# A change to a kernel

A Trainium2 kernel in Tile. Each change is traced through the code before it is run; then its result is given, and at the end why.

## The inputs

From the reference program:

~~~python
D_MODEL = 1024
BATCH = 1
SEQ = 256
DEPTH = 2
CTX_LEN = 256
GRID_W = 64
N_MIXERS = 2
FFN_DIM = 2816
N_FOURIER_GROUPS = 4
FOURIER_GROUP_DIM = D_MODEL // N_FOURIER_GROUPS
RET_HEADS = 4
RET_QK_DIM = D_MODEL // RET_HEADS
RET_V_DIM = 2 * D_MODEL // RET_HEADS
RET_QK_TOTAL = RET_HEADS * RET_QK_DIM
RET_V_TOTAL = RET_HEADS * RET_V_DIM
RET_IN_DIM = 2 * RET_QK_TOTAL + 2 * RET_V_TOTAL
RET_CHUNK = 128
ROPE_BASE = 10000.0
N_MOD = 9
NORM_EPS = 1e-6
N_FOURIER_LAYERS = (DEPTH + N_MIXERS - 1) // N_MIXERS
N_RET_LAYERS = DEPTH // N_MIXERS
D_FF = 2816
HG_DK = 128
HG_HEADS = D_MODEL // HG_DK
HG_DV = D_MODEL // HG_HEADS
HG_WK = HG_HEADS * HG_DK
HG_WV = HG_HEADS * HG_DV
HG_CHUNK = 64
ATT_PATTERNS = ((128, 1), (512, 4), (2048, 16))
ATT_GROUPS = 3
ATT_HEADS = 4
ATT_DH = 128
ATT_W = ATT_GROUPS * ATT_HEADS * ATT_DH
ATT_OUT = ATT_HEADS * ATT_DH
ROPE_THETA = 10000.0
EPS = 1e-6
P_IN = sum(SPLIT_SIZES)
_drawn_inputs = setup_inputs
def setup_inputs(seed=0):
    out = dict(first_inputs(seed))
    for name, value in second_inputs(seed + 1).items():
        if name != "x":
            out[name + "_2"] = value
    return out
def setup_inputs(seed=0):
    import zlib
    import numpy as np
    out = dict(_drawn_inputs(seed))
    spreads = {}
    factors = {'ada_b': 2.926,
     'norm_g': 4.055,
     'four_b': 8.0,
     'hgrn_lb_logits_2': 3.436,
     'attn_q_norm_2': 8.0,
     'attn_k_norm_2': 8.0}
    for name, (base, spread) in spreads.items():
        noise = np.random.default_rng([zlib.crc32(name.encode()), seed]).standard_normal(out[name].shape)
        drawn = base * np.exp(spread * noise) if base else spread * noise
        out[name] = __import__('jax').numpy.asarray(drawn.astype(out[name].dtype))
    for name, factor in factors.items():
        out[name] = (out[name] * factor).astype(out[name].dtype)
    return out
~~~

## The kernel

This version passes the check below. Parts that the changes do not touch are left out, as marked.

~~~python
import numpy as np
from collections import deque
from contextlib import ExitStack
import concourse.bass as bass
import concourse.tile as tile
from concourse import mybir
from concourse._compat import with_exitstack
F32 = mybir.dt.float32
F32R = mybir.dt.float32r
I32 = mybir.dt.int32
U8 = mybir.dt.uint8
AF = mybir.ActivationFunctionType
OP = mybir.AluOpType
# ... lines 14 to 16 left out
KT = 8
N1 = 512
N2 = 256
FF = 2816
FT = FF // 128
EPS = 1e-6
NRAW = 4
NSLOT = 44
NMM = 6
VEC = [("c", 8), ("c_ctx", 8), ("ada_b", 144), ("norm_g", 48), ("final_g", 8), ("four_b", 8),
# ... lines 27 to 34 left out
def const_tables():
# ... lines 36 to 49 left out
    row = np.repeat(np.arange(4, dtype=f), 64)
    col = np.tile(np.arange(64, dtype=f), 4)
    a = np.concatenate([row[:, None] * inv, col[:, None] * inv], axis=1).astype(f)
# ... lines 53 to 74 left out
class Ker:
    def __init__(self, tc, I, out, plan):
        self.tc, self.nc, self.I, self.out = tc, tc.nc, I, out
        self.V, self.A, self.T = self.nc.vector, self.nc.scalar, self.nc.tensor
        self.free = deque(range(NSLOT))
        self.where = {}
        self.peak = 0
        self.plan = plan
        self.asked = []
        self.ndma = self.nspl = self.nget = 0
        self.wget, self.wsplit, self.hold = -1, 0, None
        self.rawt, self.splt = {}, {}
        self.bg = deque()
# ... lines 88 to 93 stand in the diff
        self.raw = ctx.enter_context(tc.tile_pool(name="raw", bufs=NRAW))
        self.wsp = ctx.enter_context(tc.tile_pool(name="wsp", bufs=3))
        self.tmpp = ctx.enter_context(tc.tile_pool(name="tmpp", bufs=4))
        self.ar = ctx.enter_context(tc.tile_pool(name="ar", bufs=1))
        self.stp = ctx.enter_context(tc.tile_pool(name="stp", bufs=2))
        self.psp = ctx.enter_context(tc.tile_pool(name="psp", bufs=NMM, space=PSUM))
        self.pax = ctx.enter_context(tc.tile_pool(name="pax", bufs=8 - NMM, space=PSUM))
    def alloc(self, shape, dt=F32):
        i = self.free.popleft()
# ... lines 103 to 107 left out
    def rel(self, *ts):
        for t in ts:
            i, _ = self.where.pop(id(t))
            self.free.append(i)
    def tmp(self, shape, dt=F32):
        return self.tmpp.tile(shape, dt, name="tmp", tag="tmp")
# ... lines 114 to 117 left out
    def _dma(self, i):
        src, raw = self.plan[i]
        t = self.raw.tile([128, 2048], F32, name="raw", tag="raw")
        n = src.shape[1] * src.shape[2]
        v = t[:, :n].rearrange("p (k c) -> p k c", k=src.shape[1])
        self.nc.sync.dma_start(v, src)
        self.rawt[i] = (t, v, n)
    def _split(self, i):
        src, raw = self.plan[i]
        if raw:
# ... lines 128 to 131 left out
        self.A.activation(wh[:, :n], t[:, :n], AF.Copy)
        self.V.tensor_sub(wl[:, :n], t[:, :n], wh[:, :n].bitcast(F32))
        k = src.shape[1]
# ... lines 135 to 147 left out
    def get(self, src, raw=False):
        self.asked.append((src, raw))
        i = self.nget
        self.nget += 1
        if self.plan is None:
            return (self.nc, self.nc) if not raw else self.nc
        assert self.plan[i] == (src, raw) or str(self.plan[i]) == str((src, raw))
        if not raw:
            self.wget += 1
        self.pump()
        if raw:
            return self.rawt.pop(i)[1]
        return self.splt.pop(i)
    def getw(self, w, k0, k1, c0, c1):
        return self.get(w.rearrange("(k p) m -> p k m", p=128)[:, k0:k1, c0:c1])
    def tick(self):
        if self.urgent:
            f = self.urgent.popleft()
# ... lines 166 to 177 stand in the diff
        while self.pend:
            self.pend.popleft()()
    def mm3(self, ps, ah, al, bh, bl, first, last):
        T = self.T
        T.matmul(ps, ah, bh, start=first, stop=False)
        T.matmul(ps, ah, bl, start=False, stop=False)
        T.matmul(ps, al, bh, start=False, stop=last)
    def split_to(self, h, l, src):
        self.A.activation(h, src, AF.Copy)
# ... lines 187 to 197 stand in the diff
            V.scalar_tensor_tensor(y, a, 1.5, y, OP.add, OP.mult)
        return y
class Split:
    def __init__(self, K, nt, n):
        self.K, self.n, self.per = K, n, 512 // n
        self.hs, self.ls = [], []
        self.grow(nt)
    def grow(self, nt):
        K, n = self.K, self.n
        cnt = -(-nt // self.per)
        self.hs += [K.alloc([128, self.per, n], F32R) for _ in range(cnt)]
        self.ls += [K.alloc([128, self.per, n], F32R) for _ in range(cnt)]
    def h(self, k, a=0, b=None):
        return self.hs[k // self.per][:, k % self.per, a:b or self.n]
    def l(self, k, a=0, b=None):
        return self.ls[k // self.per][:, k % self.per, a:b or self.n]
    def rel(self):
        self.K.rel(*[t for t in self.hs + self.ls if t is not None])
# ... lines 216 to 218 left out
class Many:
    def __init__(self, K, nt, n, dt=F32):
        self.K, self.n, self.per = K, n, 512 // n
        cnt = -(-nt // self.per)
        self.ts = [K.alloc([128, self.per, n], dt) for _ in range(cnt)]
    def __call__(self, k, a=0, b=None):
        return self.ts[k // self.per][:, k % self.per, a:b or self.n]
    def rel(self):
        self.K.rel(*self.ts)
# ... lines 228 to 235 left out
LAT, CTX = slice(0, 256), slice(256, 512)
STREAM = (LAT, CTX)
class Model(Ker):
    def consts(self):
        nc, V = self.nc, self.V
        self.vec = self.cst.tile([128, NVEC], F32, name="vec")
        nc.scalar.dma_start(self.vec, self.I["vecs"])
        self.ident = self.cst.tile([128, 128], F32, name="ident")
        nc.scalar.dma_start(self.ident, self.I["ident"])
        self.x = self.cst.tile([128, KT, N1], F32, name="x")
        self.ada_begin()
        xv = self.I["xT"].rearrange("(k p) t -> p k t", p=128)
        nc.scalar.dma_start(self.x[:, :, LAT], xv[:, :, LAT])
# ... lines 249 to 253 left out
        self.rb = self.cst.tile([128, N2], F32, name="rb")
        self.sqs = self.cst.tile([128, N1], F32, name="sqs")
        self.mod = self.cst.tile([128, 72, 2], F32, name="mod")
        self.ca = self.cst.tile([128, 24, 2], F32, name="ca")
# ... lines 258 to 263 left out
    def v(self, name, off=0, n=8):
        return self.vec[:, VOFF[name] + off:VOFF[name] + off + n]
    def ada_first(self, ch):
        V, A, T = self.V, self.A, self.T
        w = self.I["ada_n"].rearrange("(k p) m -> p k m", p=128)
        pa = self.aux([128, 256])
        for k in range(0, KT, 2):
            r = self.get(w[:, k:k + 2, ch * D:(ch + 1) * D], raw=True)
# ... lines 272 to 276 left out
        sb = self.tmp([128, 256])
        A.activation(sb, pa, AF.Copy)
# ... lines 279 to 281 left out
        bias = self.v("ada_b", 8 * ch).rearrange("p (j i) -> p i j", i=2)
        m = self.mod[:, 8 * ch:8 * ch + 8, :].rearrange("p (j i) s -> p i j s", i=2)
        for s in range(2):
            src = pt.rearrange("p i (j q) -> p i j q", j=4)[:, :, :, s]
            V.tensor_tensor(m[:, :, :, s], src, bias, OP.add)
        self.ada_use(0, ch)
    def ada_use(self, l, ch):
        V = self.V
        g = ch // 3
        if ch % 3 == 1:
            ng = self.v("norm_g", 24 * l + 8 * g)
            for s in range(2):
                V.scalar_tensor_tensor(self.ca[:, 8 * g:8 * g + 8, s], self.mod[:, 8 * ch:8 * ch + 8, s],
                                       1.0, ng, OP.add, OP.mult)
        if ch in (2, 8):
            V.tensor_scalar(self.cm[:, (ch // 8) * 8:(ch // 8) * 8 + 8, :],
                            self.mod[:, 8 * ch:8 * ch + 8, :], 0.5, None, OP.mult)
    def ada_begin(self):
        self.cb = []
        for n in ("c", "c_ctx"):
            t = [self.alloc([128, 512]) for _ in range(2)]
            src = self.I[n + "_row"]
            for i in range(2):
                self.nc.scalar.dma_start(t[i], bass.AP(tensor=src.tensor, offset=src.offset + 512 * i,
                                                       ap=[[0, 128], [1, 512]])
                                         if self.plan is not None else None)
            self.cb.append(t)
        self.bg.append(lambda: [self.A.activation(t, t, AF.Silu) for tt in self.cb for t in tt])
    def ada_steps(self, l, ch):
# ... lines 311 to 340 stand in the diff
            q = sqs
        else:
            q = self.tmp([128, c.stop - c.start])
        if scale is None:
            self.A.activation(q, src, AF.Square)
# ... lines 346 to 353 stand in the diff
                          start=True, stop=True)
        return pc
    def rstd(self, c):
        return self.rsqrt(self.mean_sq(self.sqs[:, c]), 2)
    def bcast(self, pb, r, n):
# ... lines 359 to 365 stand in the diff
        def one():
            st["r"] = self.rstd(c)
        def tiles(d0, d1):
            def f():
                if d0 == 0:
# ... lines 371 to 388 stand in the diff
            e = slice(128 * m, 128 * m + 128)
            self.mm3(ps, wh[:, k - k0, e], wl[:, k - k0, e], X.h(k - j0, c.start, c.stop),
                     X.l(k - j0, c.start, c.stop), first and k == k0, last and k == k1 - 1)
    def gemm_n(self, ps, u, X, tt, k0=0, k1=KT):
        wh, wl = u
        for k in range(k0, k1):
# ... lines 395 to 401 stand in the diff
            G = Gs[f0] = Split(self, f1 - f0, N1)
            for f in range(f0, f1, 2):
                ug = self.getw(wg, 0, KT, 128 * f, 128 * f + 256)
                pg = [self.mm() for _ in range(2)]
                if f == 0:
                    self.hold = self.wget
                    uu = self.getw(wu, 0, KT, 128 * f, 128 * f + 256)
                    pu = [self.mm() for _ in range(2)]
                    for c in STREAM:
                        for u, p in ((ug, pg), (uu, pu)):
                            for m in range(2):
                                self.gemm_t(p[m][:, c], u, H, m, c, 0, KT, True, True)
# ... lines 414 to 416 left out
                    for m in range(2):
                        self.ffn_act(G, m, pg[m], pu[m], N1)
                    continue
                for m in range(2):
                    self.gemm_t(pg[m], ug, H, m, both, 0, KT, True, True)
                    self.tick()
                uu = self.getw(wu, 0, KT, 128 * f, 128 * f + 256)
                for m in range(2):
                    pu = self.mm()
                    self.gemm_t(pu, uu, H, m, both, 0, KT, True, True)
                    self.ffn_act(G, f - f0 + m, pg[m], pu, N1)
                    self.tick()
            self.flush()
        def down(f0, f1):
            G = Gs[f0]
            ks = ((f0, f0 + 5), (f0 + 5, f1)) if f1 - f0 > 8 else ((f0, f1),)
            for mp in range(4):
                pd = [self.mm() for _ in range(2)]
                for k0, k1 in ks:
                    u = self.getw(wd, k0, k1, 256 * mp, 256 * mp + 256)
                    for m in range(2):
                        self.gemm_t(pd[m], u, G, m, both, k0, k1, k0 == f0, k1 == f1, f0)
                        if k1 == f1:
                            self.resid(2 * mp + m, pd[m], gate, both)
                        self.tick()
            G.rel()
        up(0, 10)
        down(0, 10)
# ... lines 445 to 452 stand in the diff
        for s in range(2):
            e = slice(max(c.start, STREAM[s].start), min(c.stop, STREAM[s].stop))
# ... lines 455 to 479 stand in the diff
        n = N2 + 2 if shift else N2
        cx, c = slice(0, n), slice(0, N2)
        for hi, (f0, f1) in enumerate(self.HALVES):
            G = Split(self, f1 - f0, N2)
            for f in range(f0, f1, 2):
                ug = self.getw(wg, 0, KT, 128 * f, 128 * f + 256)
                pg = [self.mm([128, n]) for _ in range(2)]
                for m in range(2):
                    self.gemm_t(pg[m], ug, X, m, cx, 0, KT, True, True)
                    self.tick()
                uu = self.getw(wu, 0, KT, 128 * f, 128 * f + 256)
                for m in range(2):
                    pu = self.mm([128, n])
                    self.gemm_t(pu, uu, X, m, cx, 0, KT, True, True)
                    self.ffn_act(G, f - f0 + m, pg[m], pu, N2, self.rb, shift)
# ... lines 495 to 497 left out
            self.flush()
            km = (f0 + f1) // 2
            for mp in range(4):
                pd = [self.mm([128, N2]) for _ in range(2)]
                for k0, k1 in ((f0, km), (km, f1)):
                    u = self.getw(wd, k0, k1, 256 * mp, 256 * mp + 256)
                    for m in range(2):
                        self.gemm_t(pd[m], u, G, m, c, k0, k1, k0 == f0, k1 == f1, f0)
# ... lines 506 to 510 left out
            G.rel()
    def ffn_act(self, G, f, pg, pu, n, rb=None, shift=False):
        V, A = self.V, self.A
        sg = self.tmp([128, n])
        g = self.tmp([128, n])
# ... lines 516 to 518 left out
        elif shift:
            b = self.stp.tile([128, 2], F32, name="sh", tag="sh", bufs=4)
# ... lines 521 to 523 left out
            A.activation(sg, sg, AF.Silu, bias=b[:, 0:1])
            V.tensor_mul(g, pu[:, :n], rb)
            V.scalar_tensor_tensor(g, g, b[:, 1:2], sg, OP.add, OP.mult)
# ... lines 527 to 531 left out
        A.activation(G.h(f), g, AF.Copy)
        self.flush()
        self.defer(lambda: V.tensor_sub(G.l(f), g, G.h(f).bitcast(F32)))
    def resid_half(self, d, ps):
        self.V.scalar_tensor_tensor(self.x[:, d, LAT], ps, 0.5, self.x[:, d, LAT], OP.mult, OP.add)
    def dft_load(self):
        nc = self.nc
        r1 = [self.alloc([128, 512]) for _ in range(2)]
        r2 = self.alloc([128, 2, 256])
        for i in range(2):
            nc.scalar.dma_start(r1[i], self.I["dft1"][:, i])
        nc.scalar.dma_start(r2, self.I["dft2"])
        h = [self.alloc([128, 512], F32R) for _ in range(2)]
        l = [self.alloc([128, 512], F32R) for _ in range(2)]
        h2, l2 = self.alloc([128, 2, 256], F32R), self.alloc([128, 2, 256], F32R)
        for i in range(2):
            self.split_to(h[i], l[i], r1[i])
        self.split_to(h2, l2, r2)
        self.rel(*r1, r2)
        self.dft = (h, l, h2, l2)
    def fourier(self, H, g_next):
        V, A, T = self.V, self.A, self.T
        th, tl, sh, sl = self.dft
        Ys = [Split(self, 0, N2) for _ in range(2)]
        steps = [(g, s) for s in range(2) for g in range(4)]
        UV = {}
        def one(g, s):
            uh = [self.alloc([128, 512], F32R) for _ in range(2)]
            ul = [self.alloc([128, 512], F32R) for _ in range(2)]
            for tt in range(2):
                ps = self.mm()
                for dt in range(2):
                    k, c = 2 * g + dt, 256 * s + 128 * tt
                    self.mm3(ps, H.h(k, c, c + 128), H.l(k, c, c + 128), th[dt], tl[dt], dt == 0, dt == 1)
# ... lines 566 to 568 left out
            if s == 1:
                H.rel_k(2 * g)
                H.rel_k(2 * g + 1)
# ... lines 572 to 578 left out
                    c = slice(128 * mt, 128 * mt + 128)
                    e = slice(256 + 128 * mt, 384 + 128 * mt)
                    self.mm3(ps, uh[nt][:, c], ul[nt][:, c], th[nt][:, :256], tl[nt][:, :256], nt == 0, False)
                    self.mm3(ps, uh[nt][:, e], ul[nt][:, e], sh[:, nt], sl[:, nt], False, nt == 1)
                k = 2 * g + mt
                self.split_to(Y.h(k), Y.l(k), ps)
                self.tick()
            self.rel(*uh, *ul)
# ... lines 587 to 592 stand in the diff
        two(*steps[-1])
        h, l, h2, l2 = self.dft
        self.rel(*h, *l, h2, l2)
        w = self.I["four_w"][0]
        gate = lambda d, s: self.mod[:, 40 + d, s:s + 1]
        for i in range(2):
            u = self.getw(w, 0, 4, 512 * i, 512 * i + 512)
            for m in range(4):
                ps = self.mm()
                for s, c in enumerate(STREAM):
                    self.gemm_t(ps[:, c], u, Ys[s], m, LAT, 0, 4, True, True)
                self.resid(4 * i + m, ps, gate, slice(0, N1))
                self.tick()
        def evac(d, ps, c):
            s = c.start // 256
            t = self.tmp([128, 256])
            V.tensor_scalar(t, ps, self.v("four_b", d, 1), gate(d, s), OP.add, OP.mult)
# ... lines 610 to 613 left out
        H = self.by_stream(Shift, 4, w, None, g_next, evac)
        for Y in Ys:
            Y.rel()
        return H
    def ret_prep(self):
        nc, V = self.nc, self.V
        self.rr = [self.alloc([128, 2, 256]) for _ in range(2)]
        for i in range(2):
            nc.scalar.dma_start(self.rr[i], self.I["rrope"][:, 2 * i:2 * i + 2])
        self.dist = self.alloc([128, 2, 256])
        nc.scalar.dma_start(self.dist, self.I["dist"])
        src = self.I["ret_decay"]
        t = self.cst.tile([128, 4, 8], F32, name="dec")
        nc.scalar.dma_start(t[:, 0], bass.AP(tensor=src.tensor, offset=src.offset, ap=[[0, 128], [1, 8]])
                            if self.plan is not None else None)
        V.tensor_scalar(t[:, 1], t[:, 0], -1.0, None, OP.mult)
        V.tensor_tensor(t[:, 2], t[:, 0], t[:, 1], OP.max)
        V.tensor_scalar(t[:, 1], t[:, 2], -1.0, None, OP.mult)
        V.tensor_scalar(t[:, 3], t[:, 2], -256.0, None, OP.mult)
        self.dec = t
    def ret_mask(self, hd):
        V, A = self.V, self.A
# ... lines 636 to 639 left out
        t = self.tmp([128, 2, 256])
        V.tensor_scalar(ml, self.dist, 0.0, nd[:, f], OP.max, OP.mult)
        V.tensor_scalar(t, self.dist, 0.0, pd[:, b], OP.min, OP.mult)
# ... lines 643 to 647 left out
        A.activation(mc, self.dist, AF.Exp, bias=nd256[:, f], scale=nd[:, f])
        t2 = self.tmp([128, 2, 256])
        A.activation(t2, self.dist, AF.Exp, bias=nd256[:, b], scale=pd[:, b])
        V.tensor_add(mc, mc, t2)
        return ml, mc
    def rope(self, dst, ps, ct, st):
        V = self.V
        a, b = self.tmp([128, 2, 256]), self.tmp([128, 2, 256])
# ... lines 656 to 661 left out
    def retention(self, H, after):
        V, A, T = self.V, self.A, self.T
        wi, wo = self.I["ret_w_in"][0], self.I["ret_w_out"][0]
        gate = lambda d, s: self.mod[:, 40 + d, s:s + 1]
        def out_proj(hd, O, last):
            for mp in range(2):
                u = self.getw(wo, 4 * hd, 4 * hd + 4, 512 * mp, 512 * mp + 512)
                for m in range(4):
                    ps = self.mm([128, 256])
                    self.gemm_t(ps, u, O, m, LAT, 0, 4, True, True)
                    self.resid(4 * mp + m, ps, gate, LAT)
# ... lines 673 to 677 left out
        for hd in range(4):
# ... lines 679 to 681 left out
            for m in range(2):
                self.gemm_t(pq[m], uq, H, m, LAT, 0, KT, True, True)
# ... lines 684 to 690 left out
            for q in range(2):
# ... lines 692 to 694 left out
                for m in range(2):
                    ps = self.mm([128, 256])
                    self.gemm_t(ps, ug, H, m, LAT, 0, KT, True, True)
# ... lines 698 to 702 left out
            for m in range(2):
                self.gemm_t(pk[m], uk, H, m, slice(0, N1), 0, KT, True, True)
# ... lines 705 to 708 left out
            for m in range(2):
                A.activation(c32[:, m], pk[m][:, 256:], AF.Copy, scale=1.0 / 16)
# ... lines 711 to 715 left out
            def v_unit(q):
# ... lines 717 to 720 left out
                for tt in range(4):
                    ps = self.mm([128, 256])
                    self.gemm_n(ps, uv, H, tt)
# ... lines 724 to 726 left out
            def y_unit(v):
                vh, vl = v
                y = self.alloc([128, 2, 256])
                for e in range(2):
# ... lines 731 to 736 left out
                    A.activation(y[:, e], ps, AF.Copy)
# ... lines 738 to 742 left out
            for s in range(2):
                for jt in range(2):
# ... lines 745 to 748 left out
                    t = self.tmp([128, 256])
# ... lines 750 to 756 left out
            else:
# ... lines 758 to 760 left out
                H.rel()
# ... lines 762 to 769 left out
    def gnorm(self, yr, sg):
        V, A, T = self.V, self.A, self.T
        O = Split(self, 4, 256)
        st = {}
        def s1():
            sm = self.tmp([128, 256])
# ... lines 776 to 779 left out
        def means(src):
            pc = self.aux([128, 2])
            for i in range(2):
                T.matmul(pc[:, i:i + 1], src[:, 128 * i:128 * i + 128], self.oD[:, 1:2], start=True, stop=True)
            return pc
        def s2():
            mu = self.stp.tile([128, 2], F32, name="mu", tag="mu", bufs=2)
            V.tensor_copy(mu, means(st["sm"]))
            st["mu"] = mu
        def s3():
            pb = self.aux([128, 256])
            self.bcast(pb, st["mu"], 256)
            sq = [self.tmp([128, 2, 256]) for _ in range(2)]
            for i in range(4):
                y = yr[i // 2][:, i % 2]
                V.tensor_sub(y, y, pb)
# ... lines 796 to 803 left out
        def s5():
            pb = self.aux([128, 256])
            self.bcast(pb, st["r"], 256)
            for i in range(4):
                y = yr[i // 2][:, i % 2]
                V.tensor_mul(y, y, pb)
# ... lines 810 to 812 left out
        self.urgent.extend([s2, None, s3, None, None, s4, None, s5])
        return O
    def shifted_begin(self, g):
        self.X = Split(self, KT, N2 + 2)
        self.Xg = lambda d: self.ca[:, 8 * g + d, 0:1]
        for d in range(KT):
            b = self.mod[:, 24 * g + d, 0:1].to_broadcast([128, 2])
            self.A.activation(self.X.h(d, N2), b, AF.Copy)
            self.V.tensor_sub(self.X.l(d, N2), b, self.X.h(d, N2).bitcast(F32))
    def final_begin(self):
        V = self.V
        self.X = Split(self, KT, N2)
        self.fg = self.cst.tile([128, 8], F32, name="fg")
        V.tensor_mul(self.fg, self.v("final_g"), self.v("ffn1_norm_2"))
        self.Xg = lambda d: self.fg[:, d:d + 1]
# ... lines 828 to 834 stand in the diff
        def one():
            pc = self.mean_sq(self.sqs[:, LAT])
            p2 = self.mean_sq(self.sq2)
            st["r1"] = r1 = self.rsqrt(pc, 2)
            t = self.stp.tile([128, 2, 2], F32, name="fr", tag="fr", bufs=1)
            V.tensor_mul(t[:, 0], r1, r1)
            V.tensor_mul(t[:, 0], t[:, 0], p2)
            r2 = self.rsqrt(t[:, 0], 2)
            self.rt = t[:, 1]
            V.tensor_mul(self.rt, r1, r2)
            self.rel(self.sq2)
        def two():
            pb = self.aux([128, N2])
            self.bcast(pb, self.rt, N2)
            self.A.activation(self.rb, pb, AF.Copy)
        def three():
            pb = self.aux([128, N2])
            self.bcast(pb, st["r1"], N2)
            for d in range(KT):
                V.scalar_tensor_tensor(self.x[:, d, LAT], self.x[:, d, LAT], self.v("final_g", d, 1), pb,
                                       OP.mult, OP.mult)
        self.urgent.extend([one, two, three])
        return self.X
    def pre_begin(self, name, l):
        self.X = Split(self, KT, N2)
        self.Xg = lambda d: self.v(name, 8 * l + d, 1)
    def pre(self, d):
# ... lines 862 to 869 stand in the diff
        def two():
            pb = self.aux([128, N2])
            self.bcast(pb, self.rt, N2)
            self.A.activation(self.rb, pb, AF.Copy)
        self.urgent.extend([one, two])
        return self.X
    def b2_consts(self):
        nc, V, A = self.nc, self.V, self.A
        self.arope = self.x[:, 6:8, 256:].rearrange("p c (t d) -> p c t d", t=2)
        nc.scalar.dma_start(self.arope, self.I["arope"])
        self.amask = self.cst.tile([128, 2, 3, 128], F32, name="amask")
        nc.scalar.dma_start(self.amask, self.I["amask"])
# ... lines 882 to 884 left out
        for i in range(2):
            nc.scalar.dma_start(t[i], self.I["hmask"][:, 3 * i:3 * i + 3])
# ... lines 887 to 904 left out
        V.tensor_scalar(self.olb, self.lb, -1.0, 1.0, OP.mult, OP.add)
    COLS = dict(hq=0, hf=1024, hi=2048, hg=3072, aq=4096, ak=5632, av=7168, ga=8704, gb=9728)
    MIX = (("H", 0), ("H", 1), ("A", 0), ("H", 2), ("H", 3), ("A", 1), ("G", 0))
    def unit_t(self, X, n, off):
# ... lines 909 to 911 left out
        for m in range(2):
            self.gemm_t(ps[:, m], u, X, m, LAT, 0, KT, True, True)
# ... lines 914 to 923 left out
    def by_r(self, dst, ps):
        self.V.tensor_tensor(dst, ps, self.rb[:, None, :].to_broadcast([128, 2, 256]), OP.mult)
    def mixer(self, l, X):
        V, A, T, I = self.V, self.A, self.T, self.I
        self.w_in = I["w_in_2"][l]
        self.oa = Split(self, 0, N2)
        self.ob = Split(self, 0, N2)
        gq = [self.alloc([128, 3, 128]) for _ in range(2)]
        for i, n in enumerate(("attn_q_norm_2", "attn_k_norm_2")):
            src = self.I[n][l]
            self.nc.scalar.dma_start(gq[i].rearrange("p g d -> p (g d)"),
                                     bass.AP(tensor=src.tensor, offset=src.offset, ap=[[0, 128], [1, 384]])
                                     if self.plan is not None else None)
        self.gq = gq
        for kind, p in self.MIX:
            if kind == "H":
# ... lines 940 to 942 left out
            else:
                self.rel(*gq)
                sg = [Many(self, KT, N2) for _ in range(2)]
# ... lines 946 to 952 left out
        while self.bg:
            self.tick()
        for mp in range(4):
            u = self.getw(I["w_branch_a_2"][l], 0, KT, 256 * mp, 256 * mp + 256)
            ps = self.mm([128, 2, 256])
            for m in range(2):
                self.gemm_t(ps[:, m], u, self.oa, m, LAT, 0, KT, True, True)
            V.tensor_mul(sg[0].ts[mp], sg[0].ts[mp], ps)
        Mg = Split(self, KT, N2)
        for mq in range(2):
            u = self.getw(I["w_branch_b_2"][l], 0, 4, 512 * mq, 512 * mq + 512)
            for h in range(2):
                ps = self.mm([128, 2, 256])
                for m in range(2):
                    self.gemm_t(ps[:, m], u, self.ob, 2 * h + m, LAT, 0, 4, True, True)
# ... lines 968 to 976 left out
        for mp in range(4):
            u = self.getw(I["w_out_2"][l], 0, KT, 256 * mp, 256 * mp + 256)
            for m in range(2):
                ps = self.mm([128, 256])
                self.gemm_t(ps, u, Mg, m, LAT, 0, KT, True, True)
                d = 2 * mp + m
                V.tensor_add(self.x[:, d, :N2], ps, self.x[:, d, :N2])
# ... lines 984 to 986 left out
    def hgrn_in(self, l, p, X):
        V, A = self.V, self.A
        L, S, k, q, v, gt = [self.alloc([128, 2, 256]) for _ in range(6)]
        ps = self.unit_t(X, "hf", 256 * p)
        z = self.tmp([128, 2, 256])
        self.by_r(z, ps)
        A.activation(z, z, AF.Sigmoid)
        for m in range(2):
            d = 2 * p + m
            V.tensor_scalar(z[:, m], z[:, m], self.olb[:, l, d:d + 1], self.lb[:, l, d:d + 1], OP.mult, OP.add)
        V.tensor_scalar(k, z, -1.0, 1.0, OP.mult, OP.add)
# ... lines 998 to 1000 left out
        s = self.tmp([128, 2, 256])
# ... lines 1002 to 1006 left out
        for tt in range(2):
            A.activation(v[:, tt], ps[:, tt], AF.Copy, scale=self.rt[:, tt:tt + 1])
# ... lines 1009 to 1016 left out
    def hgrn_steps(self, p, L, S, k, q, v, gt):
        V, A, T = self.V, self.A, self.T
        LEV = (1, 2, 4, 8, 16, 32, 64, 128)
        st = {}
# ... lines 1021 to 1095 left out
        def out3():
            pb = self.aux([128, 512])
# ... lines 1098 to 1114 left out
    def attn_in(self, l, p, X):
        V, A = self.V, self.A
# ... lines 1117 to 1119 left out
        for kind in range(2):
            for g in range(3):
# ... lines 1122 to 1130 left out
                for tt in range(2):
                    for hd in range(2):
                        jk = self.tmpp.tile([128, 128], F32, name="jk", tag="jk", bufs=2)
# ... lines 1134 to 1152 left out
    def attn_steps(self, p, ss, QR, vv):
        V, A, T = self.V, self.A, self.T
        st = {}
        QT = {}
        def norm():
            rt = self.rt
            w = self.stp.tile([128, 3, 2], F32, name="aw", tag="aw")
            V.tensor_mul(w[:, 0], rt, rt)
            V.tensor_scalar(w[:, 0], w[:, 0], 1.0 / 128, None, OP.mult)
            s4 = ss.rearrange("p k g t h -> p (k g) t h")
            V.tensor_tensor(s4, s4, w[:, 0, None, :, None].to_broadcast([128, 6, 2, 2]), OP.mult)
            y = self.rsqrt(ss.rearrange("p k g t h -> p (k g t h)"), 24)
            y4 = y.rearrange("p (k t h) -> p k t h", k=6, t=2)
            V.tensor_tensor(s4, y4, rt[:, None, :, None].to_broadcast([128, 6, 2, 2]), OP.mult)
            V.tensor_scalar(s4[:, :3], s4[:, :3], 128.0 ** -0.5, None, OP.mult)
        def diag(kind, g):
            def f():
                qr = QR[kind, g]
                V.tensor_tensor(qr, qr, ss[:, kind, g, :, :, None].to_broadcast([128, 2, 2, 128]), OP.mult)
            return f
        def turn(kind, g):
            def f():
                qr = QR.pop((kind, g))
                pt = self.mm([128, 2, 2, 128])
                for hd in range(2):
                    for tt in range(2):
                        T.transpose(pt[:, hd, tt], qr[:, tt, hd], self.ident)
                self.rel(qr)
                t = self.alloc([128, 2, 256])
                A.activation(t, pt.rearrange("p h t q -> p h (t q)"), AF.Copy)
                QT[kind, g] = t
            return f
        BL = ((0, 0, 1), (1, 0, 0), (1, 1, 1))
        def scores(hd):
            def f():
                sm = [self.alloc([128, 3, 128]) for _ in range(3)]
                mx = self.stp.tile([128, 8], F32, name="mx", tag="mx")
                for i, (tb, sb, mk) in enumerate(BL):
                    ps = self.mm([128, 3, 128])
                    for g in range(3):
                        T.matmul(ps[:, g], QT[0, g][:, hd, 128 * tb:128 * tb + 128],
                                 QT[1, g][:, hd, 128 * sb:128 * sb + 128], start=True, stop=True)
                    V.tensor_tensor_reduce(sm[i].rearrange("p g s -> p (g s)"), ps.rearrange("p g s -> p (g s)"),
                                           self.amask[:, mk].rearrange("p g s -> p (g s)"), 1.0, -3e38,
                                           OP.add, OP.max, mx[:, i:i + 1])
                V.tensor_tensor(mx[:, 1:2], mx[:, 1:2], mx[:, 2:3], OP.max)
                V.tensor_scalar(mx[:, 0:2], mx[:, 0:2], -1.0, None, OP.mult)
                st["sm", hd], st["mx", hd] = sm, mx
            return f
        def soft(hd):
            def f():
                sm, mx = st["sm", hd], st["mx", hd]
                for i in range(3):
                    w = sm[i].rearrange("p g s -> p (g s)")
                    tb = min(i, 1)
                    A.activation(w, w, AF.Exp, bias=mx[:, tb:tb + 1], accum_out=mx[:, 3 + i:4 + i])
                V.tensor_add(mx[:, 4:5], mx[:, 4:5], mx[:, 5:6])
                V.reciprocal(mx[:, 6:8], mx[:, 3:5])
                for i in range(3):
                    V.tensor_scalar(sm[i], sm[i], mx[:, 6 + min(i, 1):7 + min(i, 1)], None, OP.mult)
                if hd == 1:
                    self.rel(*QT.values())
            return f
        def turnp(hd):
            def f():
                sm = st.pop(("sm", hd))
                pt = []
                for i, (tb, sb, mk) in enumerate(BL):
                    ps = self.mm([128, 3, 128])
                    for g in range(3):
                        T.transpose(ps[:, g], sm[i][:, g], self.ident)
                    t = self.alloc([128, 3, 128])
                    A.activation(t, ps, AF.Copy)
                    pt.append(t)
                self.rel(*sm)
                st["pt", hd] = pt
            return f
        def outs(hd):
            def f():
                if hd == 0:
                    st["po"] = self.aux([128, 2, 256])
                po, pt = st["po"], st.pop(("pt", hd))
                c = slice(128 * hd, 128 * hd + 128)
                for g in range(3):
                    T.matmul(po[:, hd, :128], vv[g][:, 0, c], pt[0][:, g], start=g == 0, stop=g == 2)
                for g in range(3):
                    for i in (1, 2):
                        T.matmul(po[:, hd, 128:], vv[g][:, i - 1, c], pt[i][:, g],
                                 start=(g == 0 and i == 1), stop=(g == 2 and i == 2))
                self.rel(*pt)
                if hd == 1:
                    self.ob.grow(2)
                    self.split_to(self.ob.hs[p], self.ob.ls[p], po)
                    self.rel(*vv)
# ... lines 1247 to 1254 left out
def small_inputs(inp):
# ... lines 1256 to 1261 left out
    return {"vecs": np.ascontiguousarray(vecs), "xT": np.ascontiguousarray(xT),
# ... lines 1263 to 1265 left out
            "ada_t": np.ascontiguousarray(aw.transpose(0, 2, 1)).reshape(2 * 9 * D, D)}
# ... lines 1267 to 1279 left out
def body(M, stop):
    I, out = M.I, M.out
# ... lines 1282 to 1284 left out
    def w(l, j):
        return I["ffn_w_gate"][l, j], I["ffn_w_up"][l, j], I["ffn_w_down"][l, j]
    M.consts()
    for s in range(2):
        for d in range(KT):
            M.stat(d, STREAM[s])
    H = Split(M, KT, N1)
    steps = M.norm_steps(0, 0, H)
    M.ada_first(0)
    steps[0]()
    M.ada_first(1)
    M.urgent.extend(steps[1:])
    M.drain_urgent()
    M.urgent.extend(M.norm_steps(0, 1, H, gap=1, per=4))
# ... lines 1299 to 1308 stand in the diff
    for l, ch in ((0, 8), (1, 0), (1, 1), (1, 2), (1, 3)):
        M.bg.extend(M.ada_steps(l, ch))
    H = M.ffn2s(H, *w(0, 1), half[1], 0)
    if upto == 2:
# ... lines 1313 to 1325 stand in the diff
            M.shifted = True
            M.shifted_begin(2)
        M.pre(d)
    M.retention(H, after)
    X = M.pre_end()
    if upto == 4:
        return dump()
    M.b2_consts()
    M.final_begin()
    def resid(d, ps):
        M.resid(d, ps, half[1], LAT)
# ... lines 1337 to 1344 left out
    for l in range(2):
        M.pre_begin("mix_norm_2", l)
        def ww(j):
            wi = I[f"ffn{j}_w_in_2"][l]
            return wi[:, :FF], wi[:, FF:], I[f"ffn{j}_w_out_2"][l]
# ... lines 1350 to 1359 left out
        else:
            M.ffn(X, *ww(2), M.resid_half, lambda d: M.nc.sync.dma_start(ov[:, d], M.x[:, d, :N2]))
@with_exitstack
def program(ctx, tc, I, out, stop=None):
    M = Model(Dummy(), I, out, None)
    M.cst = M.raw = M.wsp = M.tmpp = M.ar = M.stp = M.psp = M.pax = Dummy()
    body(M, stop)
    plan = M.asked
    M = Model(tc, I, out, plan)
# ... lines 1369 to 1374 left out
def kernel(**inputs):
# ... lines 1376 to 1379 left out
    I = {n: nc.dram_tensor("in_" + n, a.shape, mybir.dt.from_np(a.dtype), kind="ExternalInput").ap()
         for n, a in arrays.items()}
    out = nc.dram_tensor("out_xT", (D, N2), F32, kind="ExternalOutput").ap()
    with tile.TileContext(nc) as tc:
        program(tc, I, out)
    r = run_bass_kernel_spmd(nc, [{"in_" + n: a for n, a in arrays.items()}], core_ids=[0])
    return np.ascontiguousarray(r.results[0]["out_xT"].T)[None]
~~~

## The check

Each version is built for the chip and then run in the instruction-level simulator with its race detector on. The run must end, and the outputs must be finite and agree with the reference within bounds. A version can fail by a data race, a semaphore race, a deadlock, NaN or inf, wrong values, a read of memory that it has not written, or a refusal by the build. The simulator fills memory that was never written with NaN and refuses most reads of bytes that still belong to an earlier tile. Tile gives a tile its slot at its first write; tiles of one tag take their slots in the order in which the code first writes them, while other ready work may be reordered; a deadlock over slots is found when the kernel is built.

## Change 1, to the kernel above

~~~diff
--- before.py
+++ after.py
@@ -88,6 +88,7 @@
         self.urgent = deque()
         self.pend = deque()
         self.uid = 0
+        self.quiet = False
     def pools(self, ctx):
         tc = self.tc
         self.cst = ctx.enter_context(tc.tile_pool(name="cst", bufs=1))
@@ -166,12 +167,14 @@
             if f:
                 f()
         elif self.bg:
-            f = self.bg.popleft()
-            if f:
-                f()
+            if not self.quiet:
+                f = self.bg.popleft()
+                if f:
+                    f()
     def drain_urgent(self):
         while self.urgent:
             self.tick()
+        self.quiet = False
     def defer(self, fn):
         self.pend.append(fn)
     def flush(self):
@@ -187,11 +190,11 @@
         self.V.tensor_sub(l, src, h.bitcast(F32))
     def rsqrt(self, ms, n):
         V = self.V
-        t = self.tmpp.tile([128, 4, n], F32, name="nw", tag="nw", bufs=3)
-        w, h, y, a = t[:, 0], t[:, 1], t[:, 2], t[:, 3]
-        V.tensor_scalar(w, ms, EPS, None, OP.add)
-        V.tensor_scalar(y.bitcast(I32), w.bitcast(I32), -0.5, 1597463007.0, OP.mult, OP.add)
-        V.tensor_scalar(h, w, -0.5, None, OP.mult)
+        t = self.tmpp.tile([128, 3, n], F32, name="nw", tag="nw", bufs=3)
+        h, y, a = t[:, 0], t[:, 1], t[:, 2]
+        V.tensor_scalar(h, ms, EPS, -0.5, OP.add, OP.mult)
+        V.tensor_scalar(y.bitcast(I32), h.bitcast(I32), -0.5, float(0x5f3759df - 2 ** 30 - 2 ** 22), OP.mult,
+                        OP.add)
         for _ in range(3):
             V.tensor_mul(a, y, y)
             V.tensor_mul(a, a, h)
@@ -311,30 +314,29 @@
         V = self.V
         ns = 2 if (l == 0 or ch < 5) else 1
         st = {}
-        def part(q):
+        def part(q, j):
             def f():
-                row = 9216 * l + 1024 * ch + 256 * q
-                src = self.I["ada_t"][row:row + 256].rearrange("(j p) k -> p j k", p=128)
-                r = self.get(src, raw=True)
-                if q == 0:
-                    st["a"] = self.stp.tile([128, 8, 2, 2], F32, name="ada", tag="ada", bufs=2)
-                a = st["a"]
-                for j in range(2):
-                    for s in range(ns):
-                        for i in range(2):
-                            jk = self.tmpp.tile([128, 512], mybir.dt.bfloat16, name="jb", tag="jb", bufs=1)
-                            V.scalar_tensor_tensor(jk, r[:, j, 512 * i:512 * i + 512], 1.0, self.cb[s][i],
-                                                   OP.mult, OP.mult,
-                                                   accum_out=a[:, 2 * q + j, s, i:i + 1])
-                if q == 3:
+                if j == 0:
+                    row = 9216 * l + 1024 * ch + 256 * q
+                    src = self.I["ada_t"][row:row + 256].rearrange("(j p) k -> p j k", p=128)
+                    st["r"] = self.get(src, raw=True)
+                    if q == 0:
+                        st["a"] = self.stp.tile([128, 8, 2, 2], F32, name="ada", tag="ada", bufs=2)
+                r, a = st["r"], st["a"]
+                for s in range(ns):
+                    for i in range(2):
+                        jk = self.tmpp.tile([128, 512], mybir.dt.bfloat16, name="jb", tag="jb", bufs=1)
+                        V.scalar_tensor_tensor(jk, r[:, j, 512 * i:512 * i + 512], 1.0, self.cb[s][i],
+                                               OP.mult, OP.mult, accum_out=a[:, 2 * q + j, s, i:i + 1])
+                if q == 3 and j == 1:
                     for s in range(ns):
                         m = self.mod[:, 8 * ch:8 * ch + 8, s]
                         V.tensor_add(m, a[:, :, s, 0], a[:, :, s, 1])
                         V.tensor_add(m, m, self.v("ada_b", 72 * l + 8 * ch))
                     self.ada_use(l, ch)
             return f
-        return [f for q in range(4) for f in (part(q), None, None)]
-    def stat(self, d, c, sqs=None, scale=None):
+        return [f for q in range(4) for f in (part(q, 0), part(q, 1)) + ((None,) if q % 2 else ())]
+    def stat(self, d, c, sqs=None, scale=None, keep=False):
         src = self.x[:, d, c]
         sqs = self.sqs[:, c] if sqs is None else sqs
         if d == 0:
@@ -346,8 +348,11 @@
         else:
             self.A.activation(q, src, AF.Square, scale=scale)
         if d:
-            self.V.tensor_add(sqs, sqs, q)
+            if not keep:
+                self.flush()
+            self.defer(lambda: self.V.tensor_add(sqs, sqs, q))
     def mean_sq(self, sqs):
+        self.flush()
         pc = self.aux([128, 2])
         for i in range(2):
             self.T.matmul(pc[:, i:i + 1], sqs[:, 128 * i:128 * i + 128], self.oD[:, 0:1],
@@ -359,7 +364,7 @@
         for i in range(n // 128):
             self.T.transpose(pb[:, 128 * i:128 * i + 128], r[:, i:i + 1].to_broadcast([128, 128]),
                              self.ident)
-    def norm_steps(self, g, s, H, gap=2, per=2):
+    def norm_steps(self, g, s, H, wait=0, gap=2, per=2, xa=None):
         V, A = self.V, self.A
         c = STREAM[s]
         st = {}
@@ -371,18 +376,29 @@
                     st["pb"] = self.aux([128, 256])
                     self.bcast(st["pb"], st["r"], 256)
                 for d in range(d0, d1):
+                    sc, b = self.ca[:, 8 * g + d, s:s + 1], self.mod[:, 24 * g + d, s:s + 1]
+                    h, l = H.h(d, c.start, c.stop), H.l(d, c.start, c.stop)
+                    if xa:
+                        t = xa(d)
+                        V.tensor_mul(t, t, st["pb"])
+                        A.activation(h, t, AF.Identity, bias=b)
+                        self.flush()
+                        self.defer(lambda t=t, h=h, l=l, b=b: V.scalar_tensor_tensor(
+                            l, t, b, h.bitcast(F32), OP.add, OP.subtract))
+                        continue
                     t = self.tmp([128, 256])
                     V.tensor_mul(t, self.x[:, d, c], st["pb"])
-                    sc, b = self.ca[:, 8 * g + d, s:s + 1], self.mod[:, 24 * g + d, s:s + 1]
-                    h, l = H.h(d, c.start, c.stop), H.l(d, c.start, c.stop)
                     A.activation(h, t, AF.Identity, scale=sc, bias=b)
-                    V.tensor_scalar(t, t, sc, b, OP.mult, OP.add)
+                    f = self.tmp([128, 256])
+                    V.tensor_scalar(f, t, sc, b, OP.mult, OP.add)
                     self.flush()
-                    self.defer(lambda t=t, h=h, l=l: V.tensor_sub(l, t, h.bitcast(F32)))
+                    self.defer(lambda f=f, h=h, l=l: V.tensor_sub(l, f, h.bitcast(F32)))
                 if d1 == KT:
                     self.flush()
+                    if xa:
+                        xa.rel()
             return f
-        return [one] + [None] * (gap - 1) + [tiles(d, d + per) for d in range(0, KT, per)]
+        return [None] * wait + [one] + [None] * (gap - 1) + [tiles(d, d + per) for d in range(0, KT, per)]
     def gemm_t(self, ps, u, X, m, c, k0, k1, first, last, j0=0):
         wh, wl = u
         for k in range(k0, k1):
@@ -395,7 +411,7 @@
             c0 = 128 * tt
             self.mm3(ps, X.h(k, c0, c0 + 128), X.l(k, c0, c0 + 128), wh[:, k - k0], wl[:, k - k0],
                      k == k0, k == k1 - 1)
-    def ffn2s(self, H, wg, wu, wd, gate, g_next):
+    def ffn2s(self, H, wg, wu, wd, gate, g_next, mid=None, late=(1, 1, 4)):
         both = slice(0, N1)
         Gs = {}
         def up(f0, f1):
@@ -445,8 +461,10 @@
         up(10, 18)
         up(18, 22)
         H.rel()
+        if mid:
+            mid()
         down(10, 18)
-        H = self.by_stream(Gs[18], 18, wd, gate, g_next)
+        H = self.by_stream(Gs[18], 18, wd, gate, g_next, None, late)
         Gs[18].rel()
         return H
     def resid(self, d, ps, gate, c):
@@ -455,25 +473,29 @@
             if e.start < e.stop:
                 self.V.scalar_tensor_tensor(self.x[:, d, e], ps[:, e.start - c.start:e.stop - c.start],
                                             gate(d, s), self.x[:, d, e], OP.mult, OP.add)
-    def by_stream(self, G, f0, w, gate, g_next, evac=None):
+    def by_stream(self, G, f0, w, gate, g_next, evac=None, late=(1, 1, 4)):
         us = [self.getw(w, f0, f0 + 4, 0, 512)]
         self.hold = self.wget
         us.append(self.getw(w, f0, f0 + 4, 512, 1024))
         H = None
+        self.quiet = True
         for s, c in enumerate(STREAM):
+            xa = Many(self, KT, N2)
             for d in range(KT):
                 ps = self.mm([128, 256])
                 self.gemm_t(ps, us[d // 4], G, d % 4, c, f0, f0 + 4, True, True, f0)
                 (evac or (lambda d, ps, c: self.resid(d, ps, gate, c)))(d, ps, c)
                 self.stat(d, c)
+                self.A.activation(xa(d), self.x[:, d, c], AF.Copy, scale=self.ca[:, 8 * g_next + d, s:s + 1])
                 self.tick()
                 if s == 1 and d == 3:
                     self.hold = None
             if s == 0:
                 H = Split(self, KT, N1)
-                self.urgent.extend(self.norm_steps(g_next, 0, H, gap=3))
+                self.urgent.extend(self.norm_steps(g_next, 0, H, 2, 2, xa=xa))
         self.drain_urgent()
-        self.urgent.extend(self.norm_steps(g_next, 1, H, gap=1, per=4))
+        self.quiet = True
+        self.urgent.extend(self.norm_steps(g_next, 1, H, *late, xa=xa))
         return H
     HALVES = ((0, 12), (12, 22))
     def ffn(self, X, wg, wu, wd, resid, after=None, shift=False):
@@ -587,6 +609,7 @@
         for i, (g, s) in enumerate(steps):
             if s == 1 and g == 0:
                 self.drain_urgent()
+                self.quiet = True
             one(g, s)
             if i:
                 two(*steps[i - 1])
@@ -828,7 +851,7 @@
         self.sq2 = self.alloc([128, N2])
     def final_pre(self, d):
         self.pre(d)
-        self.stat(d, LAT, self.sq2, self.v("final_g", d, 1))
+        self.stat(d, LAT, self.sq2, self.v("final_g", d, 1), keep=True)
     def final_end(self):
         V = self.V
         st = {}
@@ -862,8 +885,9 @@
         x, g = self.x[:, d, LAT], self.Xg(d)
         h, l = self.X.h(d, 0, N2), self.X.l(d, 0, N2)
         self.A.activation(h, x, AF.Copy, scale=g)
-        self.V.scalar_tensor_tensor(l, x, g, h.bitcast(F32), OP.mult, OP.subtract)
-        self.stat(d, LAT)
+        self.flush()
+        self.defer(lambda: self.V.scalar_tensor_tensor(l, x, g, h.bitcast(F32), OP.mult, OP.subtract))
+        self.stat(d, LAT, keep=True)
     def pre_end(self):
         def one():
             self.rt = self.rstd(LAT)
@@ -1299,10 +1323,9 @@
     half = [lambda d, s, j=j: M.cm[:, 8 * j + d, s:s + 1] for j in range(2)]
     for ch in range(2, 8):
         M.bg.extend(M.ada_steps(0, ch))
-    H = M.ffn2s(H, *w(0, 0), half[0], 1)
+    H = M.ffn2s(H, *w(0, 0), half[0], 1, M.dft_load, (5, 2, 2))
     if upto == 0:
         return dump()
-    M.dft_load()
     H = M.fourier(H, 2)
     if upto == 1:
         return dump()
@@ -1313,13 +1336,12 @@
         return dump()
     for ch in range(4, 9):
         M.bg.extend(M.ada_steps(1, ch))
-    H = M.ffn2s(H, *w(1, 0), half[0], 1)
+    H = M.ffn2s(H, *w(1, 0), half[0], 1, M.ret_prep, (2, 1, 4))
     while M.bg:
         M.tick()
     M.rel(*M.cb[0], *M.cb[1])
     if upto == 3:
         return dump()
-    M.ret_prep()
     M.shifted = False
     def after(d):
         if not M.shifted:
~~~

### Trace

1. Hunks in order.
 - `__init__` gains `self.quiet = False`. `tick` runs a `bg` entry only while not quiet, and `drain_urgent` clears the flag.
 - `rsqrt`: the `nw` tile goes from 4 rows to 3, and the seed comes from `h`.
 - `ada_steps`: each q is split into two steps, with `st["r"]` kept between them. There are now 10 entries per chunk, formerly 12.
 - `stat`: the add into `sqs` is deferred, with `keep` deciding whether to flush first. `mean_sq` flushes.
 - `norm_steps`: new `wait` and `xa`, and a second tmp `f`.
 - `ffn2s` and `by_stream`: `mid`, `late`, and four `xa` slots per stream.
 - `fourier`: quiet is set again after its drain.
 - `final_pre` and `pre`: `keep=True`, and the write of `l` is deferred.
 - `body`: `dft_load` and `ret_prep` become `mid`.

2. `quiet` first. Can `while M.bg: M.tick()` spin for ever? After `by_stream` the flag is True, and only `drain_urgent` clears it, so a nonempty `bg` would never shrink. Ticks in `ffn2s` outside `by_stream`: ten pairs f=2..20 give 4 each, 40; `down(0,10)` gives 4·2·2 = 16; `down(10,18)` has width 8, one k range, 8. That is 64, not counting f=0. Entries: the first call has one Silu entry plus 6·10 = 61; the second 50; the third 50. Each empties before `by_stream`, provided the flag is cleared at the start of the call. That clearing would sit in the left-out lines 414 to 416, where the second stream of `H` also has to be finished. The loop in `body` then meets an empty `bg`.

3. Order of the ada work. The first `by_stream` reads `ca` for group 1, made by chunk 4, whose last entry is at most number 31 of 61. The fourier `by_stream` reads group 2 (chunks 6 and 7), done by 61. In the second call, chunk (1,1) makes group 0 before `by_stream` reads it. This closes.

4. `rsqrt`. With w = ms + EPS, `h` is -w/2, so its int bits are w_bits − 2^23 − 2^31. Times −0.5 that is −w_bits/2 + 2^22 + 2^30, and adding 0x5f3759df − 2^30 − 2^22 gives the old seed. The loop uses only `a`, `y`, `h`. Correct.

5. Slots, against NSLOT = 44. At `mid`: `Gs[10]` 16, `Gs[18]` 8, `cb` 4, `dft_load` peak 9, sum 37. In the first `by_stream`: G 8, `cb` 4, dft 6, xa0 4, H 16, xa1 4, sum 42. In `fourier` before its drain: H 16, `cb` 4, dft 6, xa1 4 make 30. At i=3 the two live `one` sets add 8 and the Y growth adds at most 6 if it is one h and one l tile per (g, s), which gives 44. In the fourier `by_stream`: Ys 16, `cb` 4, xa0 4, H 16, xa1 4, also 44. Neither total passes 44 on the printed lines; the body of `Shift` is left out.

6. `xa` life. `A.activation(xa(d), self.x[:, d, c], AF.Copy, scale=...)` writes every d before `norm_steps` reads it: for s=0 the steps are added after the d loop, and for s=1 after the drain. `xa.rel()` stands after `self.flush()`, so no deferred reader is left. `Many` has no length method, so `if xa` is true. Algebra: x·ca·pb + b, and `l` = (t + b) − h. Correct.

7. Deferred adds in `stat`. Trip d=0 writes `sqs` directly; d=1 flushes, then defers; d=7 leaves one pending add. `mean_sq` starts with `self.flush()`, so the sum is complete before the matmul. In `by_stream`, the stream-0 add left over at d=0 of stream 1 concerns other columns and is flushed at d=1. Each lambda holds its own call's `q` and `sqs`. In `final_pre` three operations are pending, and the next `pre` flushes them after one activation. `self.rel(self.sq2)` follows two `mean_sq` calls. This closes.

8. `pre`, the other deferral: `self.defer(lambda: self.V.scalar_tensor_tensor(l, x, g, h.bitcast(F32), ...))`. Trip d=0: flush, `l(0)` pending. Trip d=1: the flush emits `l(0)`, and `l(1)` is pending. Trip d=7: the flush emits `l(6)`, and `l(7)` stays pending together with the add of q. Who emits `l(7)` before the first matmul reads it?

9. Following the path after `retention(H, after)`. `after(7)` calls `M.pre(7)`. Then `X = M.pre_end()` only defines functions, does `self.urgent.extend([one, two])` and returns `self.X`. The flush is inside `one`, through `rstd` and `mean_sq`, so it waits for a tick that comes after the extension. `final_begin` replaces `self.X` and does not flush.

10. The consumer, `ffn` with `shift`: `G = Split(...)`, `ug = self.getw(...)`, `pg = [self.mm(...) ...]`, then `self.gemm_t(pg[m], ug, X, m, cx, 0, KT, True, True)`, and only afterwards `self.tick()`. The m=0 product runs k=0..7 and at k=7 issues `T.matmul(ps, ah, bl, ...)` with `X.l(7, 0, 258)`. At that point only columns 256 and 257 of `X.l(7)` have been written, by `shifted_begin`; columns 0 to 255 are in the pending lambda. The tick after m=0 runs `one`, which emits the write too late. Dependencies follow the order of tracing, so the write becomes a later access behind the read, and no semaphore puts it first.

11. Could something between flush? `get` shows `pump`, whose body is left out with lines 135 to 147; `mm` is left out too, as are 762 to 769 and 1337 to 1344. A tick inside `out_proj` after `after(7)` would find whatever is in `urgent`; `bg` was emptied, and `pre_end` has not yet added `one`. The printed code calls `self.flush()` explicitly at the end of `up` and of the `ffn` gate loop, both followed by a `getw` before the next matmul, which would be redundant if `getw` flushed. No printed line flushes on this path.

12. The same gap returns in other places. An `ffn` with `M.pre` as `after`, then `pre_end`, then `mixer`, ends in `unit_t`, whose printed `gemm_t` reads X at k=7 with `one` still queued. `final_pre` leaves its last `l` pending in the same way. The old `pre` wrote `l` at once, so the old order needed no flush here.

13. What the bytes hold: `X` is a fresh `Split` over arena slots, and slots used before still carry an earlier tile's bytes. The simulator refuses such a read. The refusal is the likely first event.

14. `ada_steps` holds `st["r"]` over one more tick, with four raw buffers. The reader comes one tick later and depends on no later DMA in the printed lines, so no cycle is shown.

15. Weighing: slots and the quiet flag close only if the left-out lines are as steps 2 and 5 assume. The deferred `l(7)` is read by the first `ffn` product after `pre_end` before it is written, on every schedule, unless a left-out line flushes. The forecast is a read of unwritten or stale tile bytes.

Verdict before the run: it reads memory that it has not written, or goes out of bounds (chance of passing: 21 in 100).

### Result

The version read memory that it had not written, or went out of bounds.

~~~text
RuntimeError: Attempt to read data for sbuf tensor s10_448_13154 (id: 1759) accessed memory that's potentially conflicting with
  - s10_295_9790 (line 105, id: 1442)
~~~

## Trying a fix

Step 8 found the fault and steps 9 to 12 its readers. The new tile is s10_448_13154; s10_295_9790, made at line 105, owned the bytes before, likely the same arena slot. The last `l` must be emitted before `pre_end` and, equally, `final_end` return `self.X`.

~~~diff
--- before.py
+++ after.py
@@ -854,4 +854,5 @@
         self.stat(d, LAT, self.sq2, self.v("final_g", d, 1), keep=True)
     def final_end(self):
+        self.flush()
         V = self.V
         st = {}
@@ -890,4 +891,5 @@
         self.stat(d, LAT, keep=True)
     def pre_end(self):
+        self.flush()
         def one():
             self.rt = self.rstd(LAT)
~~~

Both functions now empty `pend` before handing out X, so the write of `l` for d=7 and the adds into `sqs` and `sq2` are traced ahead of the next product. The flush in `mean_sq` then finds nothing left from `pre`. No tile is added, and a pending tmp is only released sooner, so slot totals stay. The remaining risk is a later fault behind this one, in the `quiet` order or the left-out lines. Chance of passing: 87 in 100.

The patched version passed the check.

The run confirms that the two flushes cure the fault in the simulator; the patched version was not run on a chip. They add no order beyond issuing the last queued operations earlier, and the other deferrals of the change stay. One run tested both hunks together, so neither is proven alone. That both tiles share an arena slot was a guess resting on left-out lines.

## Why change 1 failed

The code gives the rule: a deferred write exists only once it is flushed, and Tile orders accesses as traced. The kernel before the change wrote `l` at once in `pre`, so no flush was needed there.

A chip would be harmed (not run): the code puts the matmul ahead of the write, so it would multiply old bytes.

The trace in hindsight. The forecast was right. Steps 8 to 10 decided it and hold, and step 13 foresaw the conflict with an earlier tile. Recounted: 64 ticks against 61, 50 and 50 entries, and slot sums 37, 42 and 44, stand.

Steps 2, 5 and 11 leaned on left-out lines, and step 11's view that `getw` does not flush was an inference. The result supports it. The message names the tiles but not the product that read them. That the first `ffn` product after `pre_end` is the reader is inferred from the printed order: its call stands in the left-out lines 1337 to 1344, and parts of `b2_consts` on the same path are left out too. The further gaps of step 12, at the mixer and `final_pre`, are closed in the patched version by the two flushes. Its pass also settles steps 2, 5 and 14 for the simulator.

To carry over. When a change turns an immediate write into a deferred one, take the last trip of the loop and find the flush that issues its write before the first read, rather than one queued to run after it.
